# A change to a kernel

A Trainium2 kernel in raw Bass. Each change is traced through the code before it is run; then its result is given, and at the end why.

## The inputs

From the reference program:

~~~python
D_MODEL = 1024
BATCH = 1
SEQ = 512
DEPTH = 1
D_POOL = D_MODEL
POOL_GROUPS = 4
POOL_GROUP_DIM = D_POOL // POOL_GROUPS
POOL_WINDOWS = (2, 4, 8, 16)
D_MLSTM = D_MODEL
MLSTM_HEADS = 4
HEAD_DIM = D_MLSTM // MLSTM_HEADS
N_DIRS = 2
CONV_WIDTH = 5
CHUNK = 128
N_BRANCHES = 2
EPS = 1e-6
NEG_INIT = -1e30
SPLIT_SIZES = (D_POOL, D_POOL, D_MLSTM, D_MLSTM, D_MLSTM, D_MLSTM, D_MLSTM,
               2 * N_DIRS * MLSTM_HEADS, D_MODEL, D_MODEL)
D_IN = 2 * D_POOL + 5 * D_MLSTM + 2 * N_DIRS * MLSTM_HEADS + N_BRANCHES * D_MODEL
DEPTH_2 = 2
HEAD_DIM_2 = 64
A_Q_HEADS = 6
A_KV_HEADS = 2
WINDOW = 128
B_HEADS = 6
MOBA_BLOCK = 256
MOBA_TOPK = 3
MOBA_Q_CHUNK = 64
C_HEADS = 12
FOX_Q_BLOCK = 128
MEM_HEADS = 4
MEM_LEN = 256
EVEN_MIX = (A_Q_HEADS + B_HEADS + MEM_HEADS) * HEAD_DIM_2
ODD_MIX = (C_HEADS + MEM_HEADS) * HEAD_DIM_2
EVEN_IN = sum(EVEN_SPLIT)
ODD_IN = sum(ODD_SPLIT)
N_ALIBI = A_Q_HEADS + B_HEADS
NEG = -1e30
SCALE = HEAD_DIM_2 ** -0.5
def setup_inputs(seed=0):
    out = dict(first_inputs(seed))
    for name, value in second_inputs(seed + 1).items():
        if name != "x":
            out[name + "_2"] = value
    return out
def setup_inputs(seed=0):
    import zlib
    import numpy as np
    out = dict(_drawn_inputs(seed))
    spreads = {}
    factors = {'conv_qk_b': 8.0,
     'b_igate': 8.0,
     'e_norm_2': 8.0,
     'e_qk_norm_2': 8.0,
     'e_sinks_2': 5.937,
     'e_mem_norm_2': 8.0,
     'o_norm_2': 8.0,
     'o_qk_norm_2': 8.0,
     'o_mem_norm_2': 8.0}
    for name, (base, spread) in spreads.items():
        noise = np.random.default_rng([zlib.crc32(name.encode()), seed]).standard_normal(out[name].shape)
        drawn = base * np.exp(spread * noise) if base else spread * noise
        out[name] = __import__('jax').numpy.asarray(drawn.astype(out[name].dtype))
    for name, factor in factors.items():
        out[name] = (out[name] * factor).astype(out[name].dtype)
    return out
~~~

## The kernel

This version passes the check below. Parts that the changes do not touch are left out, as marked.

~~~python
from collections import namedtuple
from contextlib import ExitStack
import numpy as np
import concourse.bass as bass
from concourse import mybir
F32 = mybir.dt.float32
F32R = mybir.dt.float32r
BF16 = mybir.dt.bfloat16
ACT = mybir.ActivationFunctionType
ALU = mybir.AluOpType
AX = mybir.AxisListType
P = 128
D = 1024
KT = D // P
S = 512
TT = S // P
UC = 256
# ... lines 18 to 24 stand in the diff
WINDOWS = (2, 4, 8, 16)
TAPS = 5
PAD = max(WINDOWS) // 2
UW = S + 2 * PAD
CW = S + TAPS - 1
VW = HD + 2
PROB_AT = {(0, 0): 0, (1, 0): 512, (0, 1): 640, (1, 1): 1024, (0, 2): 1280, (1, 2): 1536, (0, 3): 1920, (1, 3): 2048}
PROB = 2560
CHUNKS = ((0, 1024), (1024, 1536), (1536, PROB))
COL_U, COL_ZA, COL_QK, COL_V, COL_O, COL_ZB, COL_GATES, COL_GA, COL_GB = (
    0, D, 2 * D, 4 * D, 5 * D, 6 * D, 7 * D, 7 * D + 16, 8 * D + 16)
# ... lines 36 to 45 left out
VC = {}
# ... lines 47 to 50 left out
NVEC = 256
# ... lines 52 to 55 left out
Job = namedtuple("Job", "t k0 keys q k bias v sink slot")
QK_GAINS = ([0, 0, 0, 1, 2, 2, 2, 3, 3, 3, 4, 4], [0] * 6 + [1] * 6 + [2] * 2)
def shape_constants():
    p = np.arange(P)[:, None]
    c = np.arange(S)[None, :]
    ident = np.eye(P)
# ... lines 62 to 69 left out
    return np.concatenate([ident, bones, fwd, bwd, dist, causal, window], axis=1).astype(np.float32)
# ... lines 71 to 78 left out
def inverse_slopes():
    out = np.zeros((P, (A_HEADS + B_HEADS) // 2), np.float32)
# ... lines 81 to 87 left out
        self.eng, self.sem, self.n = eng, sem, 0
# ... lines 89 to 92 left out
def hybrid_block_then_two_attention_layers(nc, A, vecs_d, consts_d, out):
    stack = ExitStack()
    with stack:
        base = (nc.sbuf_base + 63) // 64 * 64
        K = 1024
        def at(name, shape, offset, dt=F32):
            return nc.alloc_sbuf_tensor_at(name, shape, dt, offset=base + offset)
        def sem(name):
            return stack.enter_context(nc.semaphore(name))
        HT, OP, RAW, WHI, R0, R1, R2, R3, R4, CST = (
            0, 32 * K, 64 * K, 88 * K, 112 * K, 128 * K, 144 * K, 160 * K, 177 * K, 193 * K)
        ht_hi = at("ht_hi", [P, KT, S], HT, F32R)
        ht_lo = at("ht_lo", [P, KT, S], HT + 16 * K, F32R)
        op_hi = at("op_hi", [P, KT, S], OP, F32R)
        op_lo = at("op_lo", [P, KT, S], OP + 16 * K, F32R)
        raw = at("raw", [P, SLOTS, SLOT], RAW)
        wlo = at("wlo", [P, SLOTS, SLOT], RAW, F32R)
        whi = at("whi", [P, SLOTS, SLOT], WHI, F32R)
        ident = at("ident", [P, P], CST)
        bones = at("bones", [P, P], CST + 512)
        vecs = at("vecs", [P, NVEC], CST + K)
        masks1 = at("masks1", [P, 2, S], CST + 2 * K)
        masks2 = at("masks2", [P, S + P + 2 * WIN], CST + 2 * K)
        causal_b = at("causal_b", [P, P], R3 + 16 * K, BF16)
        ident_b = at("ident_b", [P, P], CST + 6 * K + 512, BF16)
        bones_r = at("bones_r", [P, P], R3 + 16 * K + 512, F32R)
        rowmax = at("rowmax", [64, S], CST + 11 * K)
        csum = at("csum", [C_HEADS, S], CST + 7 * K)
        mkT = at("mkT", [P, 2, MEM], CST + 9 * K)
        mv = at("mv", [P, MT, MEM], CST + 11 * K)
        stats = at("stats", [P, 6, 64], CST + 13 * K)
        gcol = at("gcol", [P, TT, 2, HEADS], CST + 14 * K + 512)
        floorc = at("floorc", [P, TT, 2, HEADS], CST + 14 * K + 640)
# ... lines 126 to 131 stand in the diff
        win_s = at("win_s", [P, 2, UW], R3)
        win_t = at("win_t", [P, 4, S], R3 + 5 * K)
        mixT = at("mixT", [P, KT, S], R1)
        grow = at("grow", [P, 7, S], R2 + 2 * K)
        mergedT = at("mergedT", [P, KT, S], R4)
        cpad = at("cpad", [P, 4, CW + 12], OP)
        cacc = at("cacc", [P, 4, S], OP + 10 * K)
        qkT = at("qkT", [P, 2 * KT, S], R1)
        ogT = at("ogT", [P, KT, S], R0)
        v_hi = at("v_hi", [P, TT, HEADS * VW], R3, F32R)
        v_lo = [at(f"v_lo{h}", [P, TT, HD], place, F32R)
                for h, place in enumerate((R0 + 4 * K, R0 + 8 * K, R0 + 12 * K, OP + 28 * K))]
        qk_lo = at("qk_lo", [P, 2 * KT, S], R1, F32R)
        places = [(OP + 20 * K, OP + 24 * K)] + [(R1 + 4 * K * h, R2 + 4 * K * h) for h in range(HEADS - 1)]
        qk_hi = [[at(f"{n}_hi{h}", [P, 2, S], place, F32R) for n, place in zip("qk", pair)] for h, pair in enumerate(places)]
        prob = at("prob", [P, PROB], OP)
        prob_lo = at("prob_lo", [P, PROB], OP, F32R)
        prob_mid = at("prob_mid_hi", [P, S], OP + 13 * K, F32R)
        prob_hi = [[at(f"prob_first_hi{h}", [P, 2 * S], first, F32R), prob_mid,
                    at(f"prob_last_hi{h}", [P, 2 * S], last, F32R)] for h, (first, last) in enumerate(places)]
        hrow = at("hrow", [P, TT, HD], OP + 16 * K)
        hfwd = at("hfwd", [P, 2, HD], OP + 10 * K)
        hsq = at("hsq", [P, HD], OP + 12 * K)
        gbT = at("gbT", [P, KT, S], R2)
        orow1 = at("orow1", [P, TT, D], R0)
        xagain = at("xagain", [P, TT, D], R1)
        gpost = at("gpost", [P, D], R2)
        junk = at("junk", [P, TT, S], R2 + 4 * K)
        memrow = at("memrow", [P, MT, D], R3)
        memn = at("memn", [P, MT, D], R3 + 8 * K)
        memT = [(at(f"memT_hi{i}", [P, KT, MEM], place, F32R), at(f"memT_lo{i}", [P, KT, MEM], place + 8 * K, F32R))
                for i, place in enumerate((OP, R1))]
        hn_sq, hn_rs, hn_hi, hn_lo = ([at(f"{n}{L}", [P, 2, S], place + 4 * i * K, dt) for L, place in enumerate((R3, OP + 16 * K))]
# ... lines 165 to 167 left out
        pr = at("pr", [P, 6, S], R0 + 4 * K)
        prT = [[at(f"prT{L}{i}", [P, S], place) for i, place in enumerate(places)] for L, places in enumerate((
            (R3 + 8 * K, R3 + 10 * K, R3 + 12 * K, R3 + 14 * K), (CST + 2 * K, CST + 4 * K, CST + 7 * K, R3 + 14 * K)))]
        csum_all = at("csum_all", [P, 3, S], R3 + 8 * K)
        LAYERS = []
        for name, ntile, vcols, voff in (("e", 12, 512, 24 * K), ("o", 14, 768, 28 * K)):
            LAYERS.append((at("qk_" + name, [P, ntile, S], R1), at("v_" + name, [P, TT, vcols], R1 + voff)))
        qk_parts_lo = [at("qk_e_lo", [P, 12, S], R1, F32R), at("qk_o_lo", [P, 14, S], R1, F32R)]
        mk_lo = at("mk_lo", [P, 2, MEM], CST + 9 * K, F32R)
        rowmax_dram = nc.dram_tensor("rowmax_rows", (64, S), F32, kind="Internal").ap()
        csum_dram = nc.dram_tensor("csum_rows", (C_HEADS, S), F32, kind="Internal").ap()
        acc = stack.enter_context(nc.psum_tensor("acc", [P, 4, S], F32))
        aux = stack.enter_context(nc.psum_tensor("aux", [P, 4, S], F32))
        def V(name, j=0, n=1):
            return vecs[:, VC[name] + j:VC[name] + j + n]
        act_first = sem("act_first")
        ident_in = sem("ident_in")
# ... lines 185 to 187 left out
        x_in = [sem(f"x_in{t}") for t in range(TT)]
        w_loaded = [sem(f"w_loaded_{i}") for i in range(SLOTS)]
        w_hi = sem("w_hi_by_scalar")
        w_split = sem("w_split_by_vector")
        w_split_pool = sem("w_split_by_pool")
        w_hi_half = sem("w_first_half_hi_by_scalar")
        w_split_half = sem("w_first_half_split_by_vector")
        acc_ready = sem("acc_ready")
        acc_free = sem("acc_evacuated")
        first_half_done = sem("first_half_done")
        pool_step = sem("pool_step")
        act_step = sem("act_step")
        dve_step = sem("dve_step")
        rssq_ready = sem("rssq_ready")
# ... lines 202 to 208 stand in the diff
        t_ready = sem("t_ready")
        hi_ready = sem("hi_ready")
        lo_ready = sem("lo_ready")
        conv_ready = sem("conv_ready")
        silu_ready = sem("silu_ready")
        gate_rows = sem("gate_rows")
        w_piece = sem("w_piece_by_pool")
        gate_exp = sem("gate_exp")
        gm_ready = sem("gm_ready")
# ... lines 218 to 275 left out
        plan = {}
        n_, a_ = 0, 0
        for name, units, accs in (("gates", 1, 1), ("u", 4, 4), ("za", 4, 4), ("mix", 1, 4), ("ga", 4, 4), ("pa", 4, 4),
                                  ("qk", 8, 8), ("v", 4, 4), ("ozb", 8, 8), ("gb", 4, 4), ("pb", 4, 4),
                                  ("wout", 4, 4), ("e_mem", 2, 2), ("e_qk", 6, 6), ("e_v", 2, 2),
                                  ("e_z", 4, 4), ("e_out", 4, 4), ("o_mem", 2, 2), ("o_f", 1, 1),
                                  ("o_qk", 7, 7), ("o_v", 3, 3), ("o_z", 4, 4), ("o_out", 4, 4)):
# ... lines 283 to 290 left out
        WIDE = 2 * UC
        WIDE_UNITS = {"v": 4, "wout": 4, "e_v": 2, "e_out": 4, "o_v": 2, "o_out": 4}
        UNIT_DONE, FIRST_HALVES = [], {}
        for name, (n0, a0, units) in plan.items():
# ... lines 295 to 301 left out
        def wait_unit_done(eng, n):
            if n in FIRST_HALVES:
                eng.wait_ge(first_half_done, FIRST_HALVES[n])
            else:
                eng.wait_ge(acc_ready, UNIT_DONE[n])
        def wide_bank(a, t):
            return acc[:, 2 * ((a + t // 2) % 2) + t % 2, :]
# ... lines 309 to 315 left out
        def wait_first_half_split(eng, n):
            if n in IN_HALVES:
                eng.wait_ge(w_split_half, IN_HALVES.index(n) + 1)
            else:
                wait_split(eng, n)
        def wait_split(eng, n):
            eng.wait_ge(w_split_pool if n in BY_POOL else w_split, splits(n))
        def wview(w):
            return w.rearrange("(k p) n -> p k n", p=P)
        W1 = wview(A["w_in"][0])
        E_IN, O_IN = wview(A["e_w_in_2"][0]), wview(A["o_w_in_2"][0])
        raw3 = raw[:, :, :].rearrange("p s (k c) -> p s k c", k=KT)
        raw4 = raw[:, :, :].rearrange("p s (k c) -> p s k c", k=KT // 2)
        def heads_tiles(h):
            return slice(2 * h, 2 * h + 2), slice(KT + 2 * h, KT + 2 * h + 2)
        def piece(d, j):
            lo, hi = (P * j, S) if d == 0 else (0, P * (j + 1))
            return lo, hi, slice(PROB_AT[d, j], PROB_AT[d, j] + hi - lo)
        def tr_bank(k):
            return aux[:, k % 4, :]
        def first_bank(k):
            return acc[:, k, :] if k < 4 else aux[:, k - 4, :]
        FIRST_BANKS = [(plan[name + "_z"][1]) % 2 for name in "eo"]
        def logit_pair(L, p):
            return 2 * ((FIRST_BANKS[L] + p) % 2)
        def logit_bank(L, p, e):
            return acc[:, logit_pair(L, p) + e, :]
        def trans_bank(e):
            return aux[:, e, :]
        z_bank = aux[:, 2, :]
        out_bank = aux[:, 3, :]
        ROW_TILES = (0, 3, 1, 2)
        JOBS = [[], []]
        for j in range(A_HEADS // 2):
            for t in ROW_TILES:
# ... lines 351 to 418 left out
        def _(sp):
# ... lines 420 to 430 left out
            def load(view, col, n):
                slot_free(n)
                for kh in range(2):
                    sp.dma_start(raw3[:, n % SLOTS, 4 * kh:4 * kh + 4, :],
                                 view[:, 4 * kh:4 * kh + 4, col:col + UC]).then_inc(w_loaded[n % SLOTS], 16)
            def stage(name, view, col0):
                n0, _, units = plan[name]
                for u in range(units):
                    load(view, u * UC + col0, u + n0)
# ... lines 440 to 456 left out
            for t in range(TT):
                sp.dma_start(xrow[:, t, :], xv[:, t, :]).then_inc(x_in[t], 16)
            narrow(0, W1, COL_GATES, 16)
            sp.dma_start(vecs[:, 0:KT], vecs_d[:, 0:KT]).then_inc(pre_gain_in, 16)
            load(W1, COL_U, plan["u"][0])
            sp.dma_start(vecs[:, KT:], vecs_d[:, KT:]).then_inc(vecs_in, 16)
# ... lines 463 to 555 left out
            sp.dma_start(outv[:, :, 0:WIDE], xrow[:, :, 0:WIDE]).then_inc(stored, 16)
            sp.wait_ge(acc_free, a + 3)
            sp.dma_start(outv[:, 0:2, WIDE:D], xrow[:, 0:2, WIDE:D]).then_inc(stored, 16)
            sp.wait_ge(last_rows, 1)
            sp.dma_start(outv[:, 2, WIDE:D], xrow[:, 2, WIDE:D]).then_inc(stored, 16)
            sp.wait_ge(acc_free, a + 4)
            sp.dma_start(outv[:, 3, WIDE:D], xrow[:, 3, WIDE:D]).then_inc(stored, 16)
            sp.wait_ge(stored, 64)
        @block.gpsimd
        def _(pool):
            step = Steps(pool, pool_step)
# ... lines 567 to 606 left out
            step(nc.gpsimd.memset(whi[:, slot, 0:KT * GW].bitcast(F32), 0.0))
            pool.wait_ge(w_loaded[slot], loaded(n))
            src = raw[:, slot, KT * P:KT * (P + C_HEADS)].rearrange("p (k c) -> p k c", k=KT)
            both = whi[:, slot, 0:KT * GW].rearrange("p (k c) -> p k c", k=KT)
            step(nc.gpsimd.tensor_copy(both[:, :, 0:C_HEADS], src))
# ... lines 612 to 618 left out
        def _(act):
            step = Steps(act, act_step)
            xv = A["x"][0].rearrange("(t p) d -> p t d", p=P)
            act.dma_start(ident[:], consts_d[:, 0:P]).then_inc(ident_in, 16)
            seen = {"rssq": 0, "rvar": 0, "tr": 0, "hi": 0, "hn": 0, "exp": 0, "unit": 0}
            def weight_heads(upto):
                while seen["unit"] <= min(upto, UNITS - 1):
# ... lines 626 to 631 left out
                    if n in IN_HALVES:
                        nc.scalar.activation(whi[:, slot, 0:SLOT // 2], raw[:, slot, 0:SLOT // 2], ACT.Copy).then_inc(w_hi_half, 1)
# ... lines 634 to 636 left out
                    else:
                        nc.scalar.activation(whi[:, slot, :], raw[:, slot, :], ACT.Copy).then_inc(w_hi, 1)
            def weight_head_second_half(n):
                slot = n % SLOTS
                nc.scalar.activation(whi[:, slot, SLOT // 2:SLOT], raw[:, slot, SLOT // 2:SLOT], ACT.Copy).then_inc(w_hi, 1)
# ... lines 642 to 646 left out
            def square(src, dst, t, col):
                seen["rssq"] += 1
                nc.scalar.activation(dst[:, t, :], src[:, t, :], ACT.Square,
                                     accum_out=small[:, col + t:col + t + 1]).then_inc(rssq_ready, 1)
            def root(c):
                act.wait_ge(rssq_ready, seen["rssq"])
                nc.scalar.activation(small[:, c:c + 1], small[:, c:c + 1], ACT.Sqrt, scale=1.0 / D,
                                     bias=small[:, 14:15]).then_inc(rsd_ready, 1)
            def heads_of_transposes(gain, dst, cols, bank=tr_bank, tiles=range(KT)):
                for k in tiles:
                    seen["tr"] += 1
                    act.wait_ge(tr_ready, seen["tr"])
                    nc.scalar.activation(dst[:, k, :], bank(k)[:, 0:cols], ACT.Copy,
                                         scale=V(gain, k)).then_inc(tr_hi, 1)
# ... lines 661 to 664 left out
            def evac(a, s, half, dst, func, **kw):
                act.wait_ge(acc_ready, a * 2 + 1 + half)
                ins = nc.scalar.activation(dst, acc[:, 2 * s + half:2 * s + half + 1, :], func, **kw)
                if half:
                    ins.then_inc(acc_free, 1)
            def stage(name, dst, func, bias=None):
                n0, a0, units = plan[name]
                act.wait_ge(acc_free, a0)
                for u in range(units):
                    for half in range(2):
                        j = u * 2 + half
                        kw = {} if bias is None else {"bias": V(bias[0], j + bias[1])}
                        evac(u + a0, (a0 + u) % 2, half, dst[:, j:j + 1, :], func, **kw)
                    weight_heads(n0 + u + 2)
# ... lines 679 to 692 stand in the diff
            def softplus_of_minus_abs(src, tmp):
                step(nc.scalar.activation(tmp, src, ACT.Abs))
                step(nc.scalar.activation(tmp, tmp, ACT.Exp, scale=-1.0))
                nc.scalar.activation(tmp, tmp, ACT.Ln, bias=1.0).then_inc(gate_exp, 1)
            n0, a0, units = plan["u"]
            act.wait_ge(acc_free, a0)
            for u in range(units):
                for half in range(2):
                    evac(a0 + u, (a0 + u) % 2, half, uT[:, 2 * u + half:2 * u + half + 1, PAD:PAD + S], ACT.Copy)
                weight_heads(n0 + u + 2)
# ... lines 703 to 710 left out
            stage("za", zaT, ACT.Silu)
# ... lines 712 to 715 left out
            stage("ga", mergedT, ACT.Sigmoid, ("b_merge", 0))
# ... lines 717 to 719 left out
            gmT = aux[:, 3, :].rearrange("p (t k d r) -> p t k d r", t=TT, k=2, d=2)
            for d in range(2):
                nc.scalar.activation(floorc[:, :, d, :], gmT[:, :, 1, d, 0:HEADS], ACT.Exp, scale=-1.0).then_inc(floor_ready, 1)
# ... lines 723 to 731 left out
            def qk_silu(u):
                for half in range(2):
                    j = u * 2 + half
                    act.wait_ge(conv_ready, j + 1)
                    nc.scalar.activation(qkT[:, j:j + 1, :], cacc[:, j % 4:j % 4 + 1, :], ACT.Silu,
                                         bias=V("conv_b", j)).then_inc(silu_ready, 1)
# ... lines 738 to 745 left out
            def rows_of_values(a, dst, cols, mid, behind=None):
                for t in range(TT):
                    act.wait_ge(acc_ready, 2 * a + t + 1)
# ... lines 749 to 774 left out
            def decays():
                for j in range(TT):
                    for d in range(2):
# ... lines 778 to 781 left out
                        nc.scalar.activation(tile, tile, ACT.Exp, scale=-1.0).then_inc(d_ready, 1)
# ... lines 783 to 785 left out
            for h in range(HEADS):
                a = a0 + 2 * h
                def square_of_row(t):
                    act.wait_ge(hb_ready, TT * h + t + 1)
                    nc.scalar.activation(hsq[:], hrow[:, t, :], ACT.Square,
                                         accum_out=small[:, t:t + 1]).then_inc(hssq_ready, 1)
# ... lines 792 to 797 left out
                for t in range(TT):
# ... lines 799 to 806 left out
                    nc.scalar.activation(hfwd[:, t % 2, :], aux[:, b, 0:HD], ACT.Copy,
                                         scale=small[:, 16 + 2 * (t % 2):17 + 2 * (t % 2)]).then_inc(hf_ready, 1)
# ... lines 809 to 811 left out
                nc.scalar.activation(small[:, 8:12], small[:, 4:8], ACT.Exp, scale=-0.5).then_inc(hrs_ready, 1)
# ... lines 813 to 816 left out
                for half in range(2):
                    act.wait_ge(acc_ready, 2 * a + 1 + half)
# ... lines 819 to 836 left out
            act.dma_start(gpost[:], A["norm_post_g"][0:1, :].to_broadcast([P, D])).then_inc(post_in, 16)
            n0, a0, units = plan["wout"]
            def post_square(c, t):
                act.wait_ge(acc_ready, 2 * a0 + 4 * c + t + 1)
                if c:
                    act.wait_ge(post_ssq, t + 1)
                nc.scalar.activation(junk[:, t, :], wide_bank(a0, t), ACT.Square,
                                     accum_out=stats[:, 5, 2 * t + c:2 * t + c + 1]).then_inc(post_ssq, 1)
# ... lines 845 to 854 left out
            for t in range(TT):
# ... lines 856 to 858 left out
                nc.scalar.activation(small[:, 4 + t:5 + t], stats[:, 5, 2 * t + 1:2 * t + 2], ACT.Sqrt, scale=1.0 / D,
                                     bias=stats[:, 5, 2 * t:2 * t + 1]).then_inc(post_sd, 1)
# ... lines 861 to 865 left out
            def head_norm_squares(a, half, cols, ahead=0):
                n = seen["hn"] + ahead + half
                act.wait_ge(acc_ready, 2 * a + 1 + half)
                if n >= 2:
                    act.wait_ge(sq_split, n - 1)
                nc.scalar.activation(hn_sq[L][:, n % 2, 0:cols], acc[:, 2 * (a % 2) + half, 0:cols], ACT.Square).then_inc(sq_ready, 1)
            def head_norm_rsqrt(cols):
                n0 = seen["hn"]
                for n in (n0, n0 + 1):
# ... lines 875 to 877 left out
                    nc.scalar.activation(hn_rs[L][:, n % 2, 0:cols], aux[:, n % 2, 0:cols], ACT.Ln, scale=1.0 / HD2,
                                         bias=small[:, 14:15]).then_inc(ln_done, 1)
                for n in (n0, n0 + 1):
                    act.wait_ge(ln_done, n + 1)
                    nc.scalar.activation(hn_rs[L][:, n % 2, 0:cols], hn_rs[L][:, n % 2, 0:cols], ACT.Exp, scale=-0.5).then_inc(rs_ready, 1)
                seen["hn"] += 2
            def value_rows(a, dst, tiles, u):
                act.wait_ge(acc_free, a)
                for half in range(2):
                    act.wait_ge(acc_ready, 2 * a + 1 + half)
# ... lines 888 to 896 left out
            for L, name in enumerate("eo"):
# ... lines 898 to 947 left out
                def half_of_z(hu):
                    act.wait_ge(acc_ready, 2 * az + hu + 1)
                    if hu >= 2:
                        act.wait_ge(lo_ready, 32 + 8 * L + hu - 1)
                    nc.scalar.activation(zT[:, hu % 2, :], z_bank, ACT.Tanh, scale=0.5).then_inc(th_ready, 1)
                def probabilities_of(p):
                    if pairs[p][0].sink is not None:
# ... lines 955 to 958 left out
                        at_ = VC["sinks"] + pairs[p][0].sink
                        nc.scalar.activation(pr[:, pr_slot(p, 0):pr_slot(p, 0) + 2, pairs[p][0].keys],
                                             vecs[:, at_:at_ + A_HEADS // 2 + 1:A_HEADS // 2], ACT.Copy).then_inc(sink_ready, 1)
                    for e, job in enumerate(pairs[p]):
# ... lines 963 to 967 left out
                        if job.bias is None and pairs_done + p >= 3:
                            act.wait_ge(prT_ready, pairs_done + p - 2)
                        nc.scalar.activation(tile, tile if job.bias is not None else logit_bank(L, p, e)[:, 0:job.keys], ACT.Exp,
                                             scale=-1.0, bias=stats[:, 1, i:i + 1],
                                             accum_out=stats[:, 2, i:i + 1]).then_inc(pr_ready, 1)
                def normalised(p):
                    act.wait_ge(ri_ready, pairs_done + p + 1)
                    for e, job in enumerate(pairs[p]):
                        tile = pr[:, pr_slot(p, e), 0:job.keys]
                        nc.scalar.activation(tile, tile, ACT.Copy,
                                             scale=stats[:, 4, 2 * p + e:2 * p + e + 1]).then_inc(norm_ready, 1)
# ... lines 979 to 1000 left out
        def _(dve):
            step = Steps(dve, dve_step)
            seen = {"rssq": 0, "rsd": 0, "tr": 0, "t": 0, "lo": 0, "hn": 0, "arg": 0, "unit": 0}
            v = nc.vector
            def weight_rests(upto):
                while seen["unit"] <= min(upto, UNITS - 1):
# ... lines 1007 to 1011 left out
                    if n in IN_HALVES:
                        dve.wait_ge(w_hi_half, IN_HALVES.index(n) + 1)
                        half = slice(0, SLOT // 2)
                        v.tensor_tensor(wlo[:, slot, half], raw[:, slot, half], whi[:, slot, half].bitcast(F32),
# ... lines 1016 to 1020 left out
                    dve.wait_ge(w_hi, splits(n))
                    v.tensor_tensor(wlo[:, slot, :], raw[:, slot, :], whi[:, slot, :].bitcast(F32),
                                    ALU.subtract).then_inc(w_split, 1)
            def weight_rest_second_half(n):
                slot, half = n % SLOTS, slice(SLOT // 2, SLOT)
                dve.wait_ge(w_hi, splits(n))
                v.tensor_tensor(wlo[:, slot, half], raw[:, slot, half], whi[:, slot, half].bitcast(F32),
                                ALU.subtract).then_inc(w_split, 1)
            def normalise(src, dst, tiles, col):
                for t in range(tiles):
                    scale_rows(src, dst, t, col)
            def scale_rows(src, dst, t, col):
                c = small[:, col + t:col + t + 1]
                seen["rsd"] += 1
                dve.wait_ge(rsd_ready, seen["rsd"])
                step(v.reciprocal(c, c))
                v.tensor_scalar(dst[:, t, :], src[:, t, :], c, None, ALU.mult).then_inc(xn_ready, 1)
            def rests_of_transposes(gain, hi, lo, cols, bank=tr_bank, tiles=range(KT)):
                for k in tiles:
                    seen["tr"] += 1
                    dve.wait_ge(tr_hi, seen["tr"])
                    v.scalar_tensor_tensor(lo[:, k, :], bank(k)[:, 0:cols], V(gain, k),
                                           hi[:, k, :].bitcast(F32), ALU.mult, ALU.subtract).then_inc(tr_lo, 1)
            def rest(src, hi, lo):
                seen["lo"] += 1
                dve.wait_ge(hi_ready, seen["lo"])
                v.tensor_tensor(lo, src, hi.bitcast(F32), ALU.subtract).then_inc(lo_ready, 1)
# ... lines 1048 to 1063 stand in the diff
            weight_rests(1)
            dve.wait_ge(vecs_in, 16)
            dve.wait_ge(acc_ready, 2)
            at_ = VC["b_if"]
            v.tensor_scalar(G(0), acc[0:64, 0, :], vecs[0:64, at_:at_ + 1], None, ALU.add)
            v.tensor_scalar(G(1), acc[64:128, 0, :], vecs[64:128, at_:at_ + 1], None, ALU.add).then_inc(acc_free, 1)
            dve.wait_ge(acc_free, 1)
            dve.sem_inc(gate_rows, 1)
            weight_rests(2)
            n0, a0, units = plan["u"]
            for g, w in enumerate(WINDOWS):
                dve.wait_ge(acc_free, a0 + g + 1)
                for j in (2 * g, 2 * g + 1):
                    u = uT[:, j, :]
                    src, margin = u, 1
                    step(v.tensor_tensor(win_s[:, 0, 1:UW], u[:, 0:UW - 1], u[:, 1:UW], ALU.add))
                    cur, lo, hi, shift = 0, 1, UW, 1
                    while 2 * shift < w:
                        lo, hi = lo + shift, hi - shift
                        step(v.tensor_tensor(win_s[:, 1 - cur, lo:hi], win_s[:, cur, lo - shift:hi - shift],
                                             win_s[:, cur, lo + shift:hi + shift], ALU.add))
# ... lines 1085 to 1088 left out
                    step(v.tensor_tensor(ends, ends, edge, ALU.mult))
                    if j >= 4:
                        dve.wait_ge(hi_ready, j - 3)
                    tile_written(v.scalar_tensor_tensor(win_t[:, j % 4, :], sums, 1.0 / w, u[:, PAD:PAD + S],
                                                        ALU.mult, ALU.subtract))
# ... lines 1094 to 1102 left out
            step(v.scalar_tensor_tensor(G(1), G(1), 0.0, G(2), ALU.min, ALU.subtract))
            step(v.tensor_tensor_scan(G(3), G(1), G(1), 0.0, ALU.add, ALU.bypass))
            weight_rests(n0 + 2)
            v.tensor_copy(G(4, 0, 32), G(3, 0, 32))
            step(v.tensor_tensor(G(4, 32, 64), G(1, 32, 64), G(3, 32, 64), ALU.subtract))
            step(v.tensor_tensor(G(5), G(0), G(4), ALU.subtract))
            weight_rests(n0 + 3)
            v.tensor_tensor_scan(rowmax[0:32, :], G(5, 0, 32), G(5, 0, 32), FLOOR, ALU.max, ALU.bypass)
            back = G(5, 32, 64)[:, ::-1]
            step(v.tensor_tensor_scan(rowmax[32:64, ::-1], back, back, FLOOR, ALU.max, ALU.bypass))
            dve.sem_inc(rowmax_ready, 1)
            v.tensor_tensor(G(5, 64, 128), G(4), rowmax[:], ALU.add).then_inc(gm_ready, 1)
            v.tensor_copy(ident_b[:], ident[:])
            weight_rests(n0 + 4)
            def scaled_gains():
                for name, j in (("e_qk", 0), ("e_qk", 2), ("e_qk", 4), ("o_qk", 0), ("o_qk", 2)):
                    step(v.tensor_scalar(V(name, j), V(name, j), -HD2 ** -0.5, None, ALU.mult))
                step(v.tensor_scalar(V("sinks", 0, A_HEADS), V("sinks", 0, A_HEADS), -1.0, None, ALU.mult))
                for first, gain in ((0, 0), (3, 2)):
                    step(v.tensor_scalar(V("sloped", first, 3), V("sloped", first, 3), V("e_qk", gain), None, ALU.mult))
            _, a0, _ = plan["mix"]
            dve.wait_ge(acc_free, a0)
            for g in range(4):
                s = (a0 + g) % 2
                dve.wait_ge(acc_ready, 2 * (a0 + g + 1))
                for half in range(2):
                    j = 2 * g + half
                    tile_written(v.scalar_tensor_tensor(mixT[:, j, :], acc[:, 2 * s + half, :], V("pool_scale", j),
                                                        zaT[:, j, :], ALU.mult, ALU.mult))
# ... lines 1132 to 1142 left out
            gmT = aux[:, 3, :].rearrange("p (t k d r) -> p t k d r", t=TT, k=2, d=2)
# ... lines 1144 to 1149 left out
            for u in range(units):
                for half in range(2):
                    dve.wait_ge(acc_ready, u * 2 + 2 * a0 + 1 + half)
                    m = mergedT[:, 2 * u + half, :]
                    ins = v.tensor_tensor(m, acc[:, 2 * ((a0 + u) % 2) + half, :], m, ALU.mult)
# ... lines 1155 to 1235 left out
            for h in range(HEADS):
                if 0 < h and h + 1 < HEADS:
                    rests_of_qk(h + 1)
                for t in range(TT):
# ... lines 1240 to 1246 left out
                    v.reciprocal(small[:, c:c + 2], small[:, c:c + 2]).then_inc(rden_ready, 1)
                    dve.wait_ge(rden_ready, i + 1)
                    dve.wait_ge(hf_ready, i + 1)
                    v.scalar_tensor_tensor(hrow[:, t, :], aux[:, b + 1, 0:HD], small[:, c + 1:c + 2], hfwd[:, t % 2, :],
                                           ALU.mult, ALU.add).then_inc(hb_ready, 1)
# ... lines 1252 to 1282 left out
            for u in range(units):
                for half in range(2):
                    j = 2 * u + half
                    dve.wait_ge(acc_ready, 2 * (a0 + u) + 1 + half)
# ... lines 1287 to 1309 left out
            for t in range(TT):
                gain(0, t)
                part = stats[:, 5, 2 * t:2 * t + 1]
                v.tensor_scalar(part, part, 1.0 / D, EPS, ALU.mult, ALU.add).then_inc(post_bias, 1)
# ... lines 1314 to 1316 left out
            for t in range(TT):
# ... lines 1318 to 1322 left out
                v.scalar_tensor_tensor(xrow[:, t, :], orow1[:, t, :], small[:, 4 + t:5 + t], xagain[:, t, :],
                                       ALU.mult, ALU.add).then_inc(x_rows, 1)
# ... lines 1325 to 1345 left out
            def head_norm_scale(n, a, dst, gain):
                dve.wait_ge(acc_free, a + 1)
                dve.wait_ge(rs_ready, n + 1)
                v.scalar_tensor_tensor(dst, dst, gain, hn_rs[L][:, n % 2, 0:dst.shape[-1]],
                                       ALU.mult, ALU.mult).then_inc(hn_done, 1)
            done = 0
            for L, name in enumerate("eo"):
# ... lines 1353 to 1365 left out
                if L:
                    a = plan["o_f"][1]
                    dve.wait_ge(acc_ready, 2 * (a + 1))
# ... lines 1369 to 1371 left out
                    v.scalar_tensor_tensor(R(0), acc[0:C_HEADS, 2 * (a % 2), :], vecs[0:C_HEADS, VC["o_bf"]:VC["o_bf"] + 1],
                                           R(0), ALU.add, ALU.add).then_inc(acc_free, 1)
# ... lines 1374 to 1414 left out
                def reciprocals(k):
                    dve.wait_ge(pr_ready, 2 * (done + k + 1))
                    i = 2 * k
                    v.reciprocal(stats[:, 4, i:i + 2], stats[:, 2, i:i + 2]).then_inc(ri_ready, 1)
                def biased(p, e):
# ... lines 1420 to 1425 left out
                    scale, start = 1.0, -FLOOR
                    if kind == "forget":
                        if job.t == 0:
                            dve.wait_ge(csum_in[job.slot], 16 * (h // 3 + 1))
                        bias = csum_all[:, job.slot, 0:job.keys]
                    else:
                        full = masks2[:, 0:S] if kind == "dist" else masks2[:, S + P:S + P + 2 * WIN]
                        bias = full[:, full.shape[-1] - job.keys:]
                        scale = slope
                    if job.sink is not None:
                        start = V("sinks", job.sink)
                    v.tensor_tensor_reduce(out=pr[:, pr_slot(p, e), 0:job.keys], in0=logit_bank(L, p, e)[:, 0:job.keys],
                                           in1=bias, scale=scale, scalar=start,
                                           op0=ALU.add, op1=ALU.min, accum_out=least).then_inc(nm_ready, 1)
# ... lines 1440 to 1502 left out
                def residual(c, t):
                    a = a0 + 2 * c
                    dve.wait_ge(acc_ready, 2 * a + t + 1)
# ... lines 1506 to 1531 left out
        def _(pe):
            seen = {"xn": 0, "tr": 0, "hn": 0}
            mm = nc.tensor.matmul
            def product(out_, w_hi_, w_lo_, x_hi, x_lo, first, last):
                mm(out_, w_hi_, x_hi, start=first, stop=False)
                mm(out_, w_hi_, x_lo, start=False, stop=False)
                return mm(out_, w_lo_, x_hi, start=False, stop=last)
# ... lines 1539 to 1542 left out
            def by_channels(n, a, s, b, x_hi, x_lo, cols=S):
                unit_waits(n, a)
                for half in range(2):
                    channel_half(s, b, half, x_hi, x_lo, cols, None, n)
            def channel_half(s, b, half, x_hi, x_lo, cols=S, tiles_split=None, n=None):
                for k in range(KT):
                    if tiles_split is not None and half == 0:
                        next_tile(tiles_split, k)
                    if half == 0 and k == KT // 2 and n in IN_HALVES:
                        wait_split(pe, n)
                    c = k * UC + half * P
                    ins = product(acc[:, 2 * b + half, 0:cols], whi[:, s, c:c + P], wlo[:, s, c:c + P],
                                  x_hi[:, k, :], x_lo[:, k, :], k == 0, k == KT - 1)
                ins.then_inc(acc_ready, 1)
            def by_rows(n, a, s, b, x_hi, x_lo, tiles=TT):
                unit_waits(n, a)
                per = tiles // 2
                for t in range(tiles):
                    out_ = acc[:, 2 * b + t // per, UC * (t % per):UC * (t % per) + UC]
                    for k in range(KT):
                        ins = product(out_, x_hi[:, k, P * t:P * t + P], x_lo[:, k, P * t:P * t + P],
                                      whi[:, s, k * UC:k * UC + UC], wlo[:, s, k * UC:k * UC + UC], k == 0, k == KT - 1)
                    if t % per == per - 1:
                        ins.then_inc(acc_ready, 1)
            def wide_product(n, a, t, k, x_hi, x_lo):
                s, c = n % SLOTS, WIDE * (k % 4)
                return product(wide_bank(a, t), x_hi[:, k, P * t:P * t + P], x_lo[:, k, P * t:P * t + P],
                               whi[:, s, c:c + WIDE], wlo[:, s, c:c + WIDE], k == 0, k == KT - 1)
            def wide_rows(n, a, x_hi, x_lo, between=None):
                for kh in range(2):
                    wait_split(pe, n + kh)
                    for t in range(TT):
# ... lines 1575 to 1578 left out
                        if kh:
                            ins.then_inc(acc_ready, 1)
# ... lines 1581 to 1584 left out
            def rows_as_tiles_come(n, a, x_hi, x_lo, rests_before, tiles):
                for k in tiles:
# ... lines 1587 to 1589 left out
                    for t in range(TT):
# ... lines 1591 to 1593 left out
                        if k == KT - 1:
                            ins.then_inc(acc_ready, 1)
                    if k == 3:
                        ins.then_inc(first_half_done, 1)
            def rows_stage(name, x_hi, x_lo, rests_before, with_memory, first=0):
                n0, a0, units = plan[name]
                rows_as_tiles_come(n0, a0, x_hi, x_lo, rests_before, range(first, KT))
# ... lines 1601 to 1603 left out
            def stage(name, kind, x_hi, x_lo):
                n0, a0, units = plan[name]
                for u in range(units):
                    kind(n0 + u, a0 + u, (n0 + u) % SLOTS, (a0 + u) % 2, x_hi, x_lo)
            def row_transpose(t, k):
                return nc.tensor.transpose(aux[:, k % 4, P * t:P * t + P], xnrow[:, t, P * k:P * k + P], ident[:])
            def next_tile(before, k):
                if 1 <= k and k + 3 < KT:
                    for t in range(TT):
                        ins = row_transpose(t, k + 3)
                    ins.then_inc(tr_ready, 1)
                pe.wait_ge(tr_lo, before + k + 1)
            def memory_transposes(tiles):
                if tiles[0] == 0:
                    seen["xn"] += MT
                    pe.wait_ge(xn_ready, seen["xn"])
                for k in tiles:
                    pe.wait_ge(tr_lo, seen["tr"] - 3)
                    for t in range(MT):
# ... lines 1623 to 1646 stand in the diff
            for g in range(4):
                unit_waits(n, a0 + g)
                for m in range(2):
                    for kk in range(2):
                        c = (2 * g + kk) * UC + P * m
                        ins = product(acc[:, 2 * ((a0 + g) % 2) + m, :], whi[:, n % SLOTS, c:c + P], wlo[:, n % SLOTS, c:c + P],
                                      op_hi[:, 2 * g + kk, :], op_lo[:, 2 * g + kk, :], kk == 0, kk == 1)
                    ins.then_inc(acc_ready, 1)
            pe.wait_ge(gm_ready, 1)
            for t in range(TT):
                ins = nc.tensor.transpose(aux[:, 3, P * t:P * t + P], grow[:, 5, P * t:P * t + P], ident[:])
            ins.then_inc(gmT_ready, 1)
            stage("ga", by_channels, ht_hi, ht_lo)
            pe.wait_ge(lo_ready, 16)
            stage("pa", by_channels, op_hi, op_lo)
            stage("qk", by_channels, ht_hi, ht_lo)
            for c in range(2):
                wide_rows(plan["v"][0] + 2 * c, plan["v"][1] + 2 * c, ht_hi, ht_lo)
# ... lines 1665 to 1671 left out
            def score_tiles(h, tiles):
                pe.wait_ge(qk_split, 2 * (h + 1))
                (q_hi, k_hi), (q_lo, k_lo) = qk_hi[h], (qk_lo[:, tiles_, :] for tiles_ in heads_tiles(h))
                for j in tiles:
# ... lines 1676 to 1678 left out
                    for kk in range(2):
                        ins = product(aux[:, 2 + j % 2, :], k_hi[:, kk, keys], k_lo[:, kk, keys],
                                      q_hi[:, kk, :], q_lo[:, kk, :], kk == 0, kk == 1)
                    ins.then_inc(s_ready, 1)
            def values(h):
# ... lines 1684 to 1686 left out
                for t in range(TT):
                    if t >= 2:
                        pe.wait_ge(hb_ready, TT * h + t - 1)
                    for d in range(2):
                        keys = range(0, t + 1) if d == 0 else range(t, TT)
                        for j in keys:
                            out_ = aux[:, 2 * (t % 2) + d, 0:VW]
                            at_ = PROB_AT[d, j] + P * (t - j if d == 0 else t)
                            c = [i for i, (lo, hi) in enumerate(CHUNKS) if lo <= at_ < hi][0]
                            p_hi = prob_hi[h][c][:, at_ - CHUNKS[c][0]:at_ - CHUNKS[c][0] + P]
                            values_hi = v_hi[:, j, VW * h:VW * h + VW]
                            mm(out_, p_hi, values_hi, start=j == keys[0], stop=False)
                            mm(out_[:, 0:HD], p_hi, v_lo[h][:, j, :], start=False, stop=False)
                            ins = mm(out_, prob_lo[:, at_:at_ + P], values_hi, start=False, stop=j == keys[-1])
                    ins.then_inc(pv_ready, 1)
            def output_transposes(h):
# ... lines 1703 to 1705 left out
                for e in range(2):
                    for t in range(TT):
                        ins = nc.tensor.transpose(aux[:, e, P * t:P * t + P], hrow[:, t, P * e:P * e + P], ident[:])
# ... lines 1709 to 1712 left out
            for h in range(HEADS):
                n, a = n0 + 2 * h, a0 + 2 * h
                unit_waits(n, a)
                channel_half(n % SLOTS, a % 2, 0, ht_hi, ht_lo)
# ... lines 1717 to 1720 left out
                channel_half(n % SLOTS, a % 2, 1, ht_hi, ht_lo)
# ... lines 1722 to 1726 left out
                channel_half(n % SLOTS, a % 2, 0, ht_hi, ht_lo)
# ... lines 1728 to 1737 left out
            def sum_squares(cols):
# ... lines 1739 to 1743 left out
                mm(aux[:, n % 2, 0:cols], bones_r[:], hn_lo[L][:, n % 2, 0:cols], start=False, stop=True).then_inc(ssq_ready, 1)
                seen["hn"] += 1
            done = 0
            for L, name in enumerate("eo"):
                qk, vv = LAYERS[L]
                pe.wait_ge(tr_lo, seen["tr"])
# ... lines 1750 to 1753 left out
                def first_transposes(tiles):
                    for t in tiles:
                        seen["xn"] += 1
                        pe.wait_ge(xn_ready, seen["xn"])
                        for k in range(4):
                            ins = row_transpose(t, k)
                            if t == TT - 1:
                                ins.then_inc(tr_ready, 1)
                n, a = n0 + 1, a0 + 1
                unit_waits(n, a)
                for t in range(MT):
# ... lines 1765 to 1771 left out
                    ins.then_inc(acc_ready, 1)
                split_before = seen["tr"]
                seen["tr"] += KT
                if L:
# ... lines 1776 to 1778 left out
                    def first_product(k):
# ... lines 1780 to 1786 left out
                        if k == KT - 1:
                            ins.then_inc(acc_ready, 1)
                    for k in range(KT):
# ... lines 1790 to 1793 left out
                        if k == KT - 1:
                            ins.then_inc(acc_ready, 2)
# ... lines 1796 to 1821 left out
                def z_product(i):
# ... lines 1823 to 1834 left out
                    if k == KT - 1:
                        ins.then_inc(acc_ready, 1)
# ... lines 1837 to 1840 left out
                def logits(p):
                    first = pairs[p][0]
# ... lines 1843 to 1858 left out
                def banks_free(p):
                    if p == 1:
                        pe.wait_ge(acc_free, plan[name + "_z"][1])
                    if p >= 2:
                        pe.wait_ge(nm_ready if pairs[p - 2][0].bias is not None else pr_ready, 2 * (done + p - 1))
# ... lines 1864 to 1928 left out
def pack(inputs):
    vecs = np.zeros((P, NVEC), np.float32)
# ... lines 1931 to 1967 left out
~~~

## The check

Each version is built for the chip and then run in the instruction-level simulator with its race detector on. The run must end, and the outputs must be finite and agree with the reference within bounds. A version can fail by a data race, a semaphore race, a deadlock, NaN or inf, wrong values, a read of memory that it has not written, or a refusal by the build. The simulator fills memory that was never written with NaN and refuses most reads of bytes that still belong to an earlier tile. The race detector takes semaphore waits and drains, with what follows from them, as order. Queue order serves between TensorE's matmuls and transposes, except in the row-tile case below; on another engine it does not order a compute instruction's write after an earlier compute instruction's read, whatever the distance. It also counts as data races, when nothing orders them, two engines on one PSUM bank and 32-partition quadrant, reads included; two matmuls from different row tiles of one tiling mode into one bank and quadrant; and two Pool instructions in which different Q7 cores both read or both write the same 16 partitions, the cores being counted from each operand's start partition. A wait on an engine's compute instruction covers its earlier compute instructions. Most reads of SBUF or PSUM bytes last written under another tensor's name are refused, padding included.

## Change 1, to the kernel above

~~~diff
--- before.py
+++ after.py
@@ -18,7 +18,7 @@
 SLOT = KT * UC
 SLOTS = 3
 EPS = 1e-6
-WARM = 8
+WARM = 16
 BIG = 1e30
 FLOOR = -3e38
 HEADS, HD = 4, 256
@@ -126,6 +126,8 @@
         small = at("small", [P, 24], CST + 14 * K + 768)
         xrow = at("xrow", [P, TT, D], R4)
         xnrow = at("xnrow", [P, TT, D], R0)
+        factors = at("factors", [P, P], OP)
+        zeros = at("zeros", [P, P], OP + 2 * K)
         rowmax_all = at("rowmax_all", [P, 2, S], CST + 7 * K)
         zaT = at("zaT", [P, KT, S], R0)
         uT = at("uT", [P, KT, UW], R1)
@@ -202,7 +204,8 @@
         eps_ready = sem("eps_ready")
         rsd_ready = sem("rsd_ready")
         xn_ready = sem("xn_ready")
-        xsq_by_vector = sem("xsq_by_vector")
+        zeros_ready = sem("zeros_ready")
+        factors_ready = sem("factors_of_rows_ready")
         tr_ready = sem("tr_ready")
         tr_hi = sem("tr_hi")
         tr_lo = sem("tr_lo")
@@ -679,14 +682,10 @@
             act.wait_ge(act_first, 1)
             nc.scalar.activation(small[:, 13:14], small[:, 12:13], ACT.Sqrt)
             act.wait_ge(eps_ready, 1)
-            for t in (0, 1, 3):
+            for t in range(TT):
                 act.wait_ge(x_in[t], 16)
                 square(xrow, xnrow, t, 0)
                 root(t)
-                if t == 1:
-                    act.wait_ge(xsq_by_vector, 1)
-                    nc.scalar.activation(small[:, 2:3], small[:, 2:3], ACT.Sqrt, scale=1.0 / D,
-                                         bias=small[:, 14:15]).then_inc(rsd_ready, 1)
             act.wait_ge(pre_gain_in, 16)
             heads_of_transposes("pre_g", ht_hi, S, first_bank)
             weight_heads(2)
@@ -1048,16 +1047,18 @@
             def tile_written(ins):
                 ins.then_inc(t_ready, 1)
                 seen["t"] += 1
+            v.memset(zeros[:], 0.0).then_inc(zeros_ready, 1)
             v.memset(small[:, 12:13], 1.0).then_inc(act_first, 1)
             v.memset(uT[:, :, 0:PAD], 0.0)
             v.memset(small[:, 14:15], EPS).then_inc(eps_ready, 1)
             step(v.memset(uT[:, :, PAD + S:UW], 0.0))
-            scale_rows(xrow, xnrow, 0, 0)
-            dve.wait_ge(x_in[2], 16)
-            v.tensor_tensor_reduce(out=xnrow[:, 2, :], in0=xrow[:, 2, :], in1=xrow[:, 2, :], scale=1.0, scalar=0.0,
-                                   op0=ALU.mult, op1=ALU.add, accum_out=small[:, 2:3]).then_inc(xsq_by_vector, 1)
-            for t in (1, 2, 3):
+            for t in range(3):
                 scale_rows(xrow, xnrow, t, 0)
+            dve.wait_ge(ident_in, 16)
+            seen["rsd"] += 1
+            dve.wait_ge(rsd_ready, seen["rsd"])
+            step(v.reciprocal(small[:, 3:4], small[:, 3:4]))
+            v.tensor_scalar(factors[:], ident[:], small[:, 3:4], None, ALU.mult).then_inc(factors_ready, 1)
             dve.wait_ge(pre_gain_in, 16)
             rests_of_transposes("pre_g", ht_hi, ht_lo, S, first_bank)
             G = lambda i, lo=0, hi=64: grow[lo:hi, i, :]
@@ -1623,24 +1624,51 @@
                         ins = nc.tensor.transpose(aux[:, k % 4, P * t:P * t + P], memn[:, t, P * k:P * k + P], ident[:])
                     ins.then_inc(tr_ready, 1)
                     seen["tr"] += 1
+            pe.wait_ge(zeros_ready, 1)
+            for n in range(WARM):
+                mm(first_bank(0)[:, 0:P], zeros[:], zeros[:], start=True, stop=True)
             pe.wait_ge(ident_in, 16)
-            for n in range(WARM):
-                nc.tensor.transpose(first_bank(0)[:, 0:P], ident[:], ident[:])
-            for t in range(TT):
+            for t in range(3):
                 seen["xn"] += 1
                 pe.wait_ge(xn_ready, seen["xn"])
                 for k in range(KT):
-                    ins = nc.tensor.transpose(first_bank(k)[:, P * t:P * t + P], xnrow[:, t, P * k:P * k + P], ident[:])
-                    if t == TT - 1:
-                        ins.then_inc(tr_ready, 1)
+                    nc.tensor.transpose(first_bank(k)[:, P * t:P * t + P], xnrow[:, t, P * k:P * k + P], ident[:])
+            pe.wait_ge(factors_ready, 1)
+            for k in range(KT):
+                ins = mm(first_bank(k)[:, 3 * P:S], xrow[:, 3, P * k:P * k + P], factors[:], start=True, stop=True)
+                ins.then_inc(tr_ready, 1)
             seen["tr"] += KT
             wait_split(pe, 0)
+            def gates_of_rest(k):
+                pe.wait_ge(tr_lo, k + 1)
+                return mm(acc[:, 0, :], whi[:, 0, P * k:P * k + P], ht_lo[:, k, :], start=False, stop=k == KT - 1)
             for k in range(KT):
-                pe.wait_ge(tr_lo, k + 1)
-                ins = product(acc[:, 0, :], whi[:, 0, P * k:P * k + P], wlo[:, 0, P * k:P * k + P],
-                              ht_hi[:, k, :], ht_lo[:, k, :], k == 0, k == KT - 1)
-            ins.then_inc(acc_ready, 2)
-            stage("u", by_channels, ht_hi, ht_lo)
+                pe.wait_ge(tr_hi, k + 1)
+                mm(acc[:, 0, :], whi[:, 0, P * k:P * k + P], ht_hi[:, k, :], start=k == 0, stop=False)
+                mm(acc[:, 0, :], wlo[:, 0, P * k:P * k + P], ht_hi[:, k, :], start=False, stop=False)
+                if k:
+                    gates_of_rest(k - 1)
+            gates_of_rest(KT - 1).then_inc(acc_ready, 2)
+            n, a, units = plan["u"]
+            first = acc[:, 2 * (a % 2), :]
+            for k in range(KT):
+                if k == 0:
+                    pe.wait_ge(w_hi_half, 1)
+                if k == KT // 2:
+                    pe.wait_ge(w_hi, 1)
+                w = whi[:, n % SLOTS, k * UC:k * UC + P]
+                mm(first, w, ht_hi[:, k, :], start=k == 0, stop=False)
+                mm(first, w, ht_lo[:, k, :], start=False, stop=False)
+            for k in range(KT):
+                if k == 0:
+                    wait_first_half_split(pe, n)
+                if k == KT // 2:
+                    wait_split(pe, n)
+                ins = mm(first, wlo[:, n % SLOTS, k * UC:k * UC + P], ht_hi[:, k, :], start=False, stop=k == KT - 1)
+            ins.then_inc(acc_ready, 1)
+            channel_half(n % SLOTS, a % 2, 1, ht_hi, ht_lo)
+            for u in range(1, units):
+                by_channels(n + u, a + u, (n + u) % SLOTS, (a + u) % 2, ht_hi, ht_lo)
             stage("za", by_channels, ht_hi, ht_lo)
             n, a0, _ = plan["mix"]
             pe.wait_ge(lo_ready, 8)
~~~

### Trace

1. The hunks in order.
- `WARM` goes from 8 to 16: the number of PE warm-up instructions.
- `factors` is new at OP and `zeros` at OP + 2K, each [P, P] F32, 512 bytes per partition.
- Semaphore `xsq_by_vector` goes; `zeros_ready` and `factors_ready` come.
- ACT: squares and roots now run for all four row tiles; the wait and the separate Sqrt of `small[:, 2:3]` go.
- DVE: memset of `zeros` first; `scale_rows` for t = 0..2; for t = 3 a reciprocal and `factors = ident * small[:, 3:4]`.
- PE: warm-up matmuls of `zeros` into `first_bank(0)`; transposes for t = 0..2; row tile 3 as matmuls with `factors`; gates keyed on `tr_hi`, their `ht_lo` term one trip late; the first half of unit "u" split into two sweeps.

2. Addresses of the new tensors. `factors` fills OP + 0..512 and `zeros` OP + 2048..2560, so they do not overlap. The bytes are shared with `op_hi`, `cpad` and `prob`. Does a later `op_hi` write meet PE still reading `factors`? The tiles that fill op_hi come through `tile_written`, issued after `dve.wait_ge(acc_free, a0 + g + 1)`, which follows ACT's evacuation of "u" and so PE's `acc_ready`, after every matmul on `factors`. The printed path orders them; the hi writer itself is left out.

3. Semaphore totals. `rsd_ready` formerly received three increments from `root` plus one separate one. Now `root(t)` runs four times, 4 in all. DVE counts three in `scale_rows`, then `seen["rsd"] += 1` makes 4. These agree. `xn_ready` now gets 3, and PE adds 3 to `seen["xn"]`, so later relative waits agree. `tr_ready` gets 8 from the eight `factors` matmuls, as ACT's `seen["tr"]` expects. The removed `xsq_by_vector` had one wait, also removed. `rssq_ready` goes from 3 to 4, with ACT's own count doing the same; any other user is in left-out lines.

4. Row tile 3 arithmetic. `mm(first_bank(k)[:, 3 * P:S], xrow[:, 3, P * k:P * k + P], factors[:])` gives lhsT.T @ rhs, so out[c, p] = x[p, c] * r[p] because `factors` is diagonal. That is the transposed normalised tile. Does `start=True` harm columns 0..383 of the bank? The Trainium skill's PSUM page says such a matmul clears bits over the bank, not data, and nothing accumulates onto the transposes. The values stand.

5. Order of inputs to those matmuls. `xrow[:, 3]` comes by DMA on `x_in[3]`; ACT waits for it, `root(3)` raises `rsd_ready` to 4, DVE waits 4, steps the reciprocal, then raises `factors_ready`, for which PE waits. `ident` is waited for on DVE by `dve.wait_ge(ident_in, 16)`. Eps comes by `eps_ready`. Both operands are SBUF F32, with output in PSUM: legal.

6. Warm-up. `zeros` is written under its own name by DVE, and PE waits `zeros_ready` 1. All 16 matmuls write acc bank 0, columns 0..127, and the later transposes overwrite them on the same PE queue. No other engine touches bank 0 before `tr_ready` 1.

7. Gates, first trip. `first_bank(0)` is `acc[:, 0, :]`, the very bank that the gates write. What reads the bank? ACT reads bank(0) into `ht_hi[:, 0]` and raises `tr_hi` to 1. DVE then does `dve.wait_ge(tr_hi, seen["tr"])` with 1 and reads `bank(k)[:, 0:cols]`, all 512 columns of acc bank 0, to form `ht_lo[:, 0]`, raising `tr_lo` to 1.

8. What does PE wait for? At k = 0: `pe.wait_ge(tr_hi, k + 1)`, value 1, then `mm(acc[:, 0, :], whi..., ht_hi[:, 0, :], start=True)`, which overwrites the bank. The wait orders it after ACT's read only. The old code had `pe.wait_ge(tr_lo, k + 1)` before this write; now the first `tr_lo` wait is in `gates_of_rest(0)`, called at k = 1, after two matmuls of trip 0 and two of trip 1 into bank 0. So DVE's read and PE's write are both released by `tr_hi` 1, with nothing here between them.

9. Could `wait_split(pe, 0)`, just ahead, supply the order? If unit 0 were split by DVE, its increment would come from `weight_rests(1)`, which stands after `rests_of_transposes`, and the wait would cover all eight reads. The set `BY_POOL` is in left-out lines. The printed evidence: the new code waits `w_hi_half` 1 for the first half and `w_hi` 1 for the second half of unit 1's heads, so unit 0 would add nothing to `w_hi`. That fits `w_split_pool` for unit 0, as with the narrow unit whose copies Pool makes. A Pool split says nothing of DVE's PSUM read. Had unit 0 gone through ACT's `w_hi`, the wait for 1 would be met by unit 0 and would not cover unit 1's second half, which PE reads from k = 4; that too would be a race.

10. Middle and last trips. At k = 4, PE waits `tr_hi` 5, writes bank 0 and calls `gates_of_rest(3)` on `tr_lo` 4. By then DVE's bank 0 read is ordered. The hazard is in trips 0 and 1 only. `gates_of_rest(7)` waits `tr_lo` 8, so "u" writing acc banks 2 and 3 (a = 1) comes after all DVE reads there.

11. The "u" first half. Sweep one uses whi with `w_hi_half` and `w_hi`; sweep two uses wlo behind `wait_first_half_split` and `wait_split`. `start` is True only at k = 0 of sweep one and `stop` at k = 7 of sweep two. All three products are present, and `acc_ready` rises by 1 here and 1 from `channel_half(..., 1, ...)`, as before.

12. Weighing. The new totals, names and arithmetic hold. The fault is PE's first gates matmul on acc bank 0 against DVE's `scalar_tensor_tensor` reading the same bank, both freed by `tr_hi` 1. The PSUM page makes TensorE write with VectorE read on one bank and quadrant a collision, and the bytes overlap too. A wrong value could follow, but the detector would meet the unordered pair first. The remaining doubt is the unseen membership of unit 0 in `BY_POOL`. The forecast is a data race.

Verdict before the run: it fails with a data race (chance of passing: 8 in 100).

### Result

The version failed with a data race.

~~~text
PsumBankConflict: PSUM bank conflict (core 0): PE WRITE(acc) and the earlier DVE READ(acc) both use PSUM bank 0, partitions 0-31, and nothing orders them: the earlier instruction is DVE instruction #14 and engine PE is only synchronized with DVE instructions through #13.
Prior Instruction I-2487 : DVE TensorScalarPtr wait:S[tr_hi]>=1 out=[dt.float32r@ht_lo_50_set:[[4096, 128], [1, 512]]] in=[dt.float32@acc_set:[[2048, 128], [1, 512]], dt.float32@vecs_58_set:[[256, 128], [1, 1]], dt.float32@ht_hi_49_set:[[4096, 128], [1, 512]]] op0=AluOpType.mult reverse0=False op1=AluOpType.subtract reverse1=False apply_transpose=False is_tensor_scalar_addr=False is_scalar_tensor_tensor=True is_tensor_tensor_scan=False negate_second_output=False  update:S[tr_lo]++1
Current Instruction I-4905 :  PE Matmult wait:S[tr_hi]>=1 out=[dt.float32@acc_set:[[2048, 128], [1, 512]]] in=[dt.float32r@ht_hi_49_set:[[4096, 128], [1, 512]], dt.float32r@whi_55_set:[[6144, 128], [1, 128]]] start_tensor_calc=True stop_tensor_calc=False tile_size=(128, 128) tile_position=(0, 0) 
~~~

## Trying a fix

Step 8 found it: PE's current Matmult waits only for `tr_hi` 1, and DVE instruction #14, the `ht_lo` read of bank 0, raises `tr_lo`. PE is synchronized through #13, so `wait_split(pe, 0)` gave no order. One `tr_lo` wait before the first gates write is missing.

~~~diff
--- before.py
+++ after.py
@@ -1640,4 +1640,5 @@
             seen["tr"] += KT
             wait_split(pe, 0)
+            pe.wait_ge(tr_lo, 1)
             def gates_of_rest(k):
                 pe.wait_ge(tr_lo, k + 1)
~~~

DVE raises `tr_lo` to 1 by its only read of bank 0, so every gates write now follows it. DVE needs only `tr_ready` and `tr_hi`, already raised without this PE wait, so no cycle arises, and no count changes. Banks 2 and 3 stay covered by `tr_lo` 8. The remaining risk is a second fault in the split sweep of "u", whose counts on `w_hi_half` and `w_hi` rest on left-out lines. Chance of passing: 88 in 100.

The patched version passed the check.

The run confirms that one `tr_lo` wait orders DVE's read before the gates writes and the check finds no second fault; it was not run on a chip. The patch cures the fault, giving up the overlap of trips 0 and 1 with that read. "its only read of bank 0" is false: the two additions that write `G(0)` and `G(1)` read bank 0 later, after `dve.wait_ge(acc_ready, 2)`; it is DVE's only read there before the gates writes. "DVE needs only `tr_ready` and `tr_hi`" omits `pre_gain_in`.

## Why change 1 failed

The deciding rule, that a TensorE write and a VectorE read of one bank and quadrant need order, is in the message and the Trainium skill's PSUM page. Before the change, `pe.wait_ge(tr_lo, k + 1)` guarded the bank as well as the operand `ht_lo`. That page measures wrong reads and error 1004, so a chip whose accesses overlap is harmed; not run.

The trace in hindsight. The forecast was right, by the real cause. Steps 7 and 8 decided it and hold. Step 9 rested on left-out lines, guessing that Pool splits unit 0. The result settles what matters there: `wait_split(pe, 0)` did not cover DVE's bank 0 read. Step 2's unseen hi writer of `op_hi` and step 3's unseen `rssq_ready` users showed no fault in the patched version, which keeps `factors`, `zeros` and the four roots.

To carry over. When a wait is moved to an earlier producer so that matmuls start sooner, list every engine that still reads the PSUM bank they overwrite: the old wait may have guarded the bank as well as the operand.
